# A change to a kernel

A Trainium2 kernel in Tile. Each change is traced through the code before it is run; then its result is given, and at the end why.

## The inputs

From the reference program:

~~~python
D_MODEL = 1024
BATCH = 1
SEQ = 2048
DEPTH = 2
DEC_BATCH = 1
DEC_SEQ = 512
PAST_LEN = 128
HEAD_DIM = 64
N_HEADS = D_MODEL // HEAD_DIM
N_KV_HEADS = N_HEADS // 4
GROUP = N_HEADS // N_KV_HEADS
ATTN_WIDTH = N_HEADS * HEAD_DIM
KV_WIDTH = N_KV_HEADS * HEAD_DIM
ATTN_IN_WIDTH = 2 * ATTN_WIDTH + 2 * KV_WIDTH
WINDOW = 128
BLOCK = 128
NUM_BUCKETS = 32
MAX_DISTANCE = 128
N_FGROUPS = 4
FGROUP_CH = D_MODEL // N_FGROUPS
FOURIER_WIDTH = D_MODEL
RMS_EPS = 1e-6
N_MIXERS = 2
N_ATTN_LAYERS = (DEPTH + 1) // 2
N_FOURIER_LAYERS = DEPTH // 2
kernel_name = "hybrid_window_gqa_fnet_encoder"
_drawn_inputs = setup_inputs
def setup_inputs(seed: int = 0) -> dict:
    key = jax.random.key(seed)
    ks = jax.random.split(key, 12)
    f32 = jnp.float32
    return {
        "x_prompt": jax.random.normal(ks[0], (BATCH, SEQ, D_MODEL), f32),
        "x_sample": jax.random.normal(ks[1], (DEC_BATCH, DEC_SEQ, D_MODEL), f32),
        "rel_bias": 0.5 * jax.random.normal(ks[2], (NUM_BUCKETS, N_HEADS), f32),
        "attn_norm": 1.0 + 0.02 * jax.random.normal(ks[3], (N_ATTN_LAYERS, D_MODEL), f32),
        "attn_w_in": jax.random.normal(ks[4], (N_ATTN_LAYERS, D_MODEL, ATTN_IN_WIDTH), f32) * D_MODEL ** -0.5,
        "attn_w_out": jax.random.normal(ks[5], (N_ATTN_LAYERS, ATTN_WIDTH, D_MODEL), f32) * ATTN_WIDTH ** -0.5,
        "attn_sink": 0.5 * jax.random.normal(ks[6], (N_ATTN_LAYERS, N_HEADS), f32),
        "fourier_norm": 1.0 + 0.02 * jax.random.normal(ks[7], (N_FOURIER_LAYERS, D_MODEL), f32),
        "fourier_w_gate": jax.random.normal(ks[8], (N_FOURIER_LAYERS, D_MODEL, FOURIER_WIDTH), f32) * D_MODEL ** -0.5,
        "fourier_w_out": jax.random.normal(ks[9], (N_FOURIER_LAYERS, FOURIER_WIDTH, D_MODEL), f32) * FOURIER_WIDTH ** -0.5,
        "final_norm": 1.0 + 0.02 * jax.random.normal(ks[10], (D_MODEL,), f32),
    }
def setup_inputs(seed=0):
    import zlib
    import numpy as np
    out = dict(_drawn_inputs(seed))
    spreads = {}
    factors = {'attn_norm': 8.0, 'attn_sink': 8.0, 'fourier_norm': 36.032, 'final_norm': 8.532}
    for name, (base, spread) in spreads.items():
        noise = np.random.default_rng([zlib.crc32(name.encode()), seed]).standard_normal(out[name].shape)
        drawn = base * np.exp(spread * noise) if base else spread * noise
        out[name] = __import__('jax').numpy.asarray(drawn.astype(out[name].dtype))
    for name, factor in factors.items():
        out[name] = (out[name] * factor).astype(out[name].dtype)
    return out
~~~

## The kernel

This version passes the check below.

~~~python
import math
from contextlib import ExitStack
import concourse.bass as bass
from concourse import mybir
from concourse.masks import make_identity
from concourse._compat import with_exitstack
F32 = mybir.dt.float32
F32R = mybir.dt.float32r
BF16 = mybir.dt.bfloat16
I32 = mybir.dt.int32
AF = mybir.ActivationFunctionType
ALU = mybir.AluOpType
PSUM = bass.MemoryType.PSUM
ISSUE = mybir.DependencyInfo(mybir.DependencyClass.NoSync, mybir.DependencyReason.DATA)
DRAM = bass.MemoryType.DRAM
P = 128
D = 1024
SEQ = 2048
DEC = 512
T = SEQ + DEC
KD = D // P
NH = 16
HD = 64
EPS = 1e-6
WARM = 12
LAG = 3
AVLAG = 2
BIG = 1.0e30
LINE = 512
LATE = (0, 8, 9, 10, 11, 12)
CH = 512
CHUNKS = [(2048, SEQ, T), (0, 0, SEQ), (512, 0, SEQ), (1024, 0, SEQ), (1536, 0, SEQ)]
def f32(ap):
    return ap.bitcast(F32)
@with_exitstack
def encoder(
    ctx, tc, x, xT, w_in, w_out, rel_bias, sink, g0, onehot, w_gate, w_fout, g1, gf, chan, tabs, mirror, y_prompt, y_sample
):
    nc = tc.nc
    PE, ACT, DVE, POOL, SP = nc.tensor, nc.scalar, nc.vector, nc.gpsimd, nc.sync
    cpool = ctx.enter_context(tc.tile_pool(name="cpool", bufs=1))
    main = ctx.enter_context(tc.tile_pool(name="main", bufs=1))
    wstack = ctx.enter_context(ExitStack())
    wp = wstack.enter_context(tc.tile_pool(name="wp", bufs=1, side="right"))
    dram = ctx.enter_context(tc.tile_pool(name="dram", bufs=1, space=DRAM))
    psum = ctx.enter_context(tc.tile_pool(name="psum", bufs=6, space=PSUM))
    ident = cpool.tile([P, P], F32, name="ident")
    make_identity(nc, ident)
    ones = cpool.tile([P, P], F32, name="ones")
    DVE.memset(ones, 1.0)
    mhalf = cpool.tile([P, 8], F32, name="mhalf")
    POOL.memset(mhalf, -0.5)
    g0s = cpool.tile([P, KD], F32, name="g0s")
    SP.dma_start(g0s, g0.rearrange("(k p) -> p k", p=P))
    x1d = dram.tile([T, D], F32, name="x1d")
    s2d = [dram.tile([n, D], F32, name=f"s2d{i}") for i, n in enumerate((SEQ, DEC))]
    odd = dram.tile([4, 2, P, D], F32, name="odd")
    gsd = dram.tile([4, P, D], F32, name="gsd")
    wsd = [dram.tile([P, 2, D], F32R, name=f"wsd{i}") for i in range(28)]
    def bank(name):
        return psum.tile([P, 512], F32, tag="bank", name=name)
    def inv_rms(ss, n, name):
        inv = main.tile([P, 8], F32, tag="inv", bufs=2, name=name)
        DVE.tensor_scalar(inv[:, :n], ss[:, :n], 1.0 / D, EPS, ALU.mult, ALU.add)
        POOL.tensor_tensor(inv[:, :n], inv[:, :n], mhalf[:, :n], ALU.pow)
        return inv
    def matmul3(out, a, b, start, stop, w=None):
        PE.matmul(out, a[0], b[0], start=start, stop=False)
        PE.matmul(out, a[0], b[1], start=False, stop=False)
        PE.matmul(out, a[1], b[0], start=False, stop=stop)
    def load_w(c, n, name, lo_engine=None, late=None):
        w = wp.tile([P, 2, D], F32R, align_bytes=LINE, tag="w", bufs=4, name=f"w{name}")
        if c:
            SP.dma_start(f32(w), f32(wsd[n]))
            return w[:, 0], w[:, 1]
        w32 = stage[late is not None or n > 19 or n in (6, 7, 18, 19)](f"w32{name}")
        load = SP.dma_start(w32, w_in[n] if n < 20 else w_out[(n - 20) // 4, (n - 20) % 4])
        if late:
            after(load, late)
        ACT.copy(w[:, 0], w32)
        if lo_engine is None:
            for i in range(4):
                cs = slice(i * 256, i * 256 + 256)
                POOL.tensor_tensor(w[:, 1, cs], w32[:, cs], f32(w[:, 0, cs]), ALU.subtract)
        else:
            lo_engine.tensor_tensor(w[:, 1], w32, f32(w[:, 0]), ALU.subtract)
        if late or n not in LATE:
            (SP if lo_engine else POOL).dma_start(f32(wsd[n]), f32(w))
        return w[:, 0], w[:, 1]
    stage = []
    def after(ins, anchor):
        if anchor is not None:
            tc.add_manual_dep(ins.ins, anchor.ins.name, ISSUE, reason="issue order")
    def attention_phase():
        with ExitStack() as es:
            ap = es.enter_context(tc.tile_pool(name="attn", bufs=1))
            spsum = es.enter_context(tc.tile_pool(name="spsum", bufs=1, space=PSUM))
            stage.append(lambda name: wp.tile([P, D], F32, align_bytes=LINE, tag="uT", bufs=8, name=name))
            stage.append(lambda name: ap.tile([P, D], F32, tag="x", bufs=3, name=name))
            def stats(c):
                tok, lo_t, hi_t = CHUNKS[c]
                nt = min(640, hi_t - tok) // P
                ss = main.tile([P, 8], F32, tag="ss", bufs=2, name=f"ss{c}")
                def one(i):
                    xt = ap.tile([P, D], F32, tag="x", bufs=3, name=f"xs{c}_{i}")
                    after(SP.dma_start(xt, x[tok + i * P : tok + (i + 1) * P, :]), last_exp[0])
                    sq = ACT.activation(xt, xt, AF.Square, accum_out=ss[:, i : i + 1])
                    after(sq, last_exp[0])
                return [lambda i=i: one(i) for i in range(nt)] + [lambda: inv_rms(ss, nt, f"inv{c}")]
            def spread(c, inv):
                tok, lo_t, hi_t = CHUNKS[c]
                nt = min(640, hi_t - tok) // P
                invb = ap.tile([P, 640], F32, tag="invb", name=f"invb{c}")
                for i0 in range(0, nt, 4):
                    m = min(4, nt - i0)
                    ps = bank(f"ib{c}_{i0}")
                    dg = ap.tile([P, 4, P], F32, tag="tmp", bufs=2, name=f"dg{c}_{i0}")
                    DVE.tensor_tensor(
                        dg[:, :m], ident.unsqueeze(1).to_broadcast([P, m, P]),
                        inv[:, i0 : i0 + m].unsqueeze(2).to_broadcast([P, m, P]), ALU.mult,
                    )
                    PE.matmul(ps[:, : m * P], ones, dg[:, :m].rearrange("p i q -> p (i q)"), start=True, stop=True)
                    ACT.copy(invb[:, i0 * P : (i0 + m) * P], ps[:, : m * P])
                return invb
            def make_h(c, invb):
                tok, lo_t, hi_t = CHUNKS[c]
                n = min(640, hi_t - tok)
                hs, halo = [], []
                for k in range(KD):
                    if invb is None:
                        if k % 2 == 0:
                            xk2 = wp.tile([P, 2, CH], F32, align_bytes=LINE, tag="uT", bufs=8, name=f"xk{c}_{k}")
                        xk = xk2[:, k % 2]
                    else:
                        xk = ap.tile([P, 640], F32, tag="xk", bufs=2, name=f"xk{c}_{k}")
                    SP.dma_start(xk[:, :n], xT[k * P : (k + 1) * P, tok : tok + n])
                    if invb is not None:
                        after(POOL.tensor_tensor(xk[:, :n], xk[:, :n], invb[:, :n], ALU.mult), last_evac[0])
                    h = main.tile([P, 2, CH], F32R, align_bytes=LINE, tag="hT", bufs=8, name=f"h{c}_{k}")
                    gk = g0s[:, k : k + 1]
                    ACT.activation(h[:, 0, :], xk[:, :CH], AF.Copy, scale=gk)
                    DVE.scalar_tensor_tensor(h[:, 1, :], xk[:, :CH], gk, f32(h[:, 0, :]), ALU.mult, ALU.subtract)
                    hs.append((h[:, 0], h[:, 1]))
                    if n > CH:
                        if k % 4 == 0:
                            hl = wp.tile([P, 4, 2, P], F32R, align_bytes=LINE, tag="uT", bufs=8, name=f"hl{c}_{k}")
                        ACT.activation(hl[:, k % 4, 0], xk[:, CH:], AF.Copy, scale=gk)
                        DVE.scalar_tensor_tensor(
                            hl[:, k % 4, 1], xk[:, CH:], gk, f32(hl[:, k % 4, 0]), ALU.mult, ALU.subtract
                        )
                        halo.append((hl[:, k % 4, 0], hl[:, k % 4, 1]))
                return hs, halo
            idle = ap.tile([P, 512], BF16, tag="s", bufs=2, name="idle")
            DVE.memset(idle, 0.0)
            ps = bank("idle")
            for i in range(WARM):
                PE.matmul(ps, idle[:, :P], idle, start=True, stop=True)
            early = [load_w(0, 8, "k0_0", DVE)]
            hs, halo = make_h(0, None)
            early.append(load_w(0, 9, "k0_1", DVE))
            def bias_rows():
                rowd = dram.tile([NH, 512], F32, name="rowd")
                rb = ap.tile([33, NH], F32, tag="tmp", bufs=2, name="rb")
                DVE.memset(rb[32:33], 1.0)
                SP.dma_start(rb[:32], rel_bias)
                oh = ap.tile([33, 512], F32, tag="s", bufs=2, name="oh")
                SP.dma_start(oh, onehot)
                bp = bank("bp")
                PE.matmul(bp[:NH], rb, oh, start=True, stop=True)
                brow = ap.tile([NH, 512], F32, tag="tmp", bufs=2, name="brow")
                DVE.tensor_copy(brow, bp[:NH])
                SP.dma_start(rowd, brow)
                sk = ap.tile([P, NH], F32, tag="sk", name="sk")
                SP.dma_start(sk, bass.AP(sink.tensor, sink.offset, [[0, P], [1, NH]]))
                DVE.tensor_scalar(sk, sk, -1.0, None, ALU.mult)
                return rowd, sk
            spt = []
            for i in range(2):
                s = spsum.tile([P, 512], F32, name=f"spt{i}")
                DVE.memset(s, 0.0)
                spt.append(s)
            kall = ap.tile([P, 4, 2, 768], F32R, align_bytes=LINE, name="kwin")
            kwin = [kall[:, g] for g in range(4)]
            vblk = {}
            nS = [0]
            last_exp, last_evac = [None], [None]
            def scaled(ps, invb, name):
                if invb is not None:
                    DVE.tensor_tensor(ps, ps, invb[:, :CH], ALU.mult)
                return ps
            def kv_proj(c, hs, halo, norms=None, early=None):
                tok, lo_t, hi_t = CHUNKS[c]
                first = tok == lo_t
                own0 = 0 if first else P
                n = CH - own0
                if not first:
                    for g in range(4):
                        DVE.tensor_copy(kwin[g][:, :, 0:256], f32(kwin[g][:, :, 512:768]))
                inv = invb = None
                def evac_k(t, ps, n, wc):
                    ps = scaled(ps, invb, f"k{t}")
                    for j in range(2):
                        kw = kwin[2 * t + j]
                        sp = ps[j * 64 : j * 64 + 64, :n]
                        cs = slice(wc, wc + n)
                        for rows in (slice(0, 64), slice(64, 128)):
                            ACT.copy(kw[rows, 0, cs], sp)
                            DVE.tensor_tensor(kw[rows, 1, cs], sp, f32(kw[rows, 0, cs]), ALU.subtract)
                wk = early or [load_w(c, 8 + t, f"k{c}_{t}", DVE) for t in range(2)]
                def wslice(w, k, c0, n):
                    hi, lo = w[k // 4]
                    ks = slice((k % 4) * 256 + c0, (k % 4) * 256 + c0 + n)
                    return hi[:, ks], lo[:, ks]
                def cols(h, c0, n):
                    return h[0][:, c0 : c0 + n], h[1][:, c0 : c0 + n]
                kps = [bank(f"kp{c}_{t}")[:, :n] for t in range(2)]
                for k in range(KD):
                    for t in range(2):
                        matmul3(kps[t], wslice(wk, k, t * P, P), cols(hs[k], own0, n), k == 0, k == KD - 1)
                if halo:
                    ps = bank(f"kh{c}")[:, :256]
                    for k in range(KD):
                        matmul3(ps, halo[k], wslice(wk, k, 0, 256), k == 0, k == KD - 1)
                    kh = ap.tile([P, 256], F32, tag="tmp", bufs=2, name=f"kh{c}")
                    ACT.copy(kh, ps)
                wv = []
                if norms is not None:
                    wv.append(load_w(c, 10, f"v{c}_0", DVE))
                    inv = norms()
                else:
                    for t in range(2):
                        evac_k(t, kps[t], n, own0 + P)
                wv += [load_w(c, 10 + t, f"v{c}_{t}", DVE) for t in range(len(wv), 2)]
                blocks = [(hs, own0 + i * P, (tok + own0) // P + i) for i in range(n // P)]
                if halo:
                    blocks.append((halo, 0, tok // P + 4))
                for i0 in range(0, len(blocks), 4):
                    group = blocks[i0 : i0 + 4]
                    ps = [bank(f"vp{c}_{i0}_{i}")[:, :256] for i in range(len(group))]
                    for k in range(KD):
                        for i, (src, c0, b) in enumerate(group):
                            matmul3(ps[i], cols(src[k], c0, P), wslice(wv, k, 0, 256), k == 0, k == KD - 1)
                    for i, (src, c0, b) in enumerate(group):
                        v = ap.tile([P, 4, 2, HD], F32R, align_bytes=LINE, tag="v", bufs=6, name=f"v{c}_{b}")
                        vp = ps[i].rearrange("p (g d) -> p g d", g=4)
                        sc = 0.5
                        if inv is not None:
                            sc = ap.tile([P, 1], F32, tag="vsc", bufs=2, name=f"vsc{c}_{b}")
                            DVE.tensor_scalar(sc, inv[:, i : i + 1], 0.5, None, ALU.mult)
                        ACT.activation(v[:, :, 0, :], vp, AF.Copy, scale=sc)
                        DVE.scalar_tensor_tensor(v[:, :, 1, :], vp, sc, f32(v[:, :, 0, :]), ALU.mult, ALU.subtract)
                        vblk[b] = v
                if norms is not None:
                    invb = spread(c, inv)
                    for t in range(2):
                        evac_k(t, kps[t], n, own0 + P)
                if halo:
                    pt = bank(f"kht{c}")[:, :256]
                    for t in range(2):
                        PE.transpose(pt[:, t * P : t * P + P], kh[:, t * P : t * P + P], ident)
                        evac_k(t, pt[:, t * P : t * P + P], P, CH + P)
                return invb
            def qg_proj(c, p, hs, res, invb=None):
                steps = []
                st = {}
                def load():
                    st["q"] = load_w(c, p, f"q{c}_{p}", None if p else DVE)
                    st["g"] = load_w(c, 12 + p, f"g{c}_{p}", None if p else DVE)
                def mm(which, k):
                    if k == 0:
                        st["ps" + which] = bank(f"{which}p{c}_{p}")
                    ks = slice(k * P, (k + 1) * P)
                    w = st[which]
                    matmul3(st["ps" + which], (w[0][:, ks], w[1][:, ks]), hs[k], k == 0, k == KD - 1)
                def evac_q():
                    ps = scaled(st["psq"], invb, f"q{p}")
                    qab = ap.tile([P, 2, CH], F32R, align_bytes=LINE, tag="qab", bufs=2, name=f"qab{c}_{p}")
                    qa, qb = qab[:, 0], qab[:, 1]
                    ACT.activation(qa[0:64], ps[0:64], AF.Copy, scale=-0.125)
                    DVE.scalar_tensor_tensor(qa[64:128], ps[0:64], -0.125, f32(qa[0:64]), ALU.mult, ALU.subtract)
                    ACT.activation(qb[64:128], ps[64:128], AF.Copy, scale=-0.125)
                    DVE.scalar_tensor_tensor(qb[0:64], ps[64:128], -0.125, f32(qb[64:128]), ALU.mult, ALU.subtract)
                    res["q"] = (qa, qb)
                def evac_g():
                    ps = scaled(st["psg"], invb, f"g{p}")
                    th = ap.tile([P, CH], F32, tag="tmp", bufs=2, name=f"th{c}_{p}")
                    ACT.activation(th, ps, AF.Tanh, scale=0.5)
                    s = ap.tile([P, CH], F32, tag="s", bufs=2, name=f"s{c}_{p}")
                    DVE.scalar_tensor_tensor(s, th, 1.0, ps, ALU.add, ALU.mult)
                    res["s"] = s
                steps.append(load)
                for k in range(KD):
                    steps.append(lambda k=k: mm("q", k))
                steps.append(evac_q)
                for k in range(KD):
                    steps.append(lambda k=k: mm("g", k))
                steps.append(evac_g)
                return steps
            def attention(c, p, res, uTs):
                tok, lo_t, hi_t = CHUNKS[c]
                g = p // 2
                st = {}
                def start():
                    bt = ap.tile([P, 2, 386], F32, tag="bias", bufs=2, name=f"b{c}_{p}")
                    SP.dma_start(
                        bt[:, :, 1:385],
                        bass.AP(rowd.tensor, rowd.offset + p * 1024, [[1, P], [512, 2], [1, 384]]),
                    )
                    DVE.tensor_copy(bt[:, :, 0], sk[:, 2 * p : 2 * p + 2])
                    DVE.tensor_copy(bt[:, :, 385], sk[:, 2 * p : 2 * p + 2])
                    st["bias"] = bt
                    uT = wp.tile([P, 2, CH], F32R, align_bytes=LINE, tag="uT", bufs=8, name=f"uT{c}_{p}")
                    uTs.append((uT[:, 0], uT[:, 1]))
                    st["uT"] = uT
                def span(b):
                    gb = tok // P + b
                    k0 = 1 if tok + b * P == lo_t else 0
                    k1 = 2 if tok + (b + 1) * P == hi_t else 3
                    return gb, k0, k1
                def scores(b, j):
                    gb, k0, k1 = span(b)
                    q = res["q"][j][:, b * P : (b + 1) * P]
                    ps = spt[nS[0] % 2]
                    nS[0] += 1
                    for part in range(2):
                        PE.matmul(
                            ps[:, 2 + k0 * P : 2 + k1 * P],
                            q,
                            kwin[g][:, part, b * P + k0 * P : b * P + k1 * P],
                            start=part == 0,
                            stop=part == 1,
                        )
                    e0, e1 = (1 + k0 * P, 386) if k1 == 3 else (0, 1 + k1 * P)
                    n = e1 - e0
                    s = ap.tile([P, 388], F32, tag="S", bufs=LAG + 2, name=f"S{c}_{p}_{b}_{j}")
                    mn, den = s[:, 386:387], s[:, 387:388]
                    DVE.tensor_tensor_reduce(
                        out=s[:, e0:e1], in0=ps[:, 1 + e0 : 1 + e1], in1=st["bias"][:, j, 386 - e1 : 386 - e0][:, ::-1],
                        scale=1.0, scalar=3.0e38, op0=ALU.add, op1=ALU.min, accum_out=mn,
                    )
                    last_exp[0] = ACT.activation(
                        s[:, e0:e1], s[:, e0:e1], AF.Exp, bias=mn, scale=-1.0, accum_out=den
                    )
                    DVE.reciprocal(den, den)
                    ks = slice(1 + k0 * P, 1 + k1 * P)
                    DVE.tensor_scalar(s[:, ks], s[:, ks], den, None, ALU.mult)
                    st[b, j] = s
                def transp(b, j):
                    gb, k0, k1 = span(b)
                    s = st.pop((b, j))
                    if j == 0:
                        st["pt", b] = ap.tile([P, 2, 3, 2, P], F32R, align_bytes=LINE, tag="pt", bufs=2, name=f"pts{c}_{p}_{b}")
                    hi, lo = (st["pt", b][:, i] for i in range(2))
                    ps = bank(f"pt{c}_{p}_{b}_{j}").rearrange("p (k q) -> p k q", q=P)
                    for kb in range(k0, k1):
                        PE.transpose(ps[:, kb, :], s[:, 1 + kb * P : 1 + (kb + 1) * P], ident)
                    ACT.copy(hi[:, k0:k1, j, :], ps[:, k0:k1, :])
                    DVE.tensor_tensor(lo[:, k0:k1, j, :], ps[:, k0:k1, :], f32(hi[:, k0:k1, j, :]), ALU.subtract)
                def av(b):
                    gb, k0, k1 = span(b)
                    pts = st.pop(("pt", b))
                    hi, lo = (pts[:, i] for i in range(2))
                    if b % 2 == 0:
                        st["av"] = bank(f"av{c}_{p}_{b}")
                    out = st["av"][:, (b % 2) * 256 : (b % 2) * 256 + 256]
                    for kb in range(k0, k1):
                        v = vblk[gb - 1 + kb][:, g].rearrange("p a d -> p (a d)")
                        for part, pt in enumerate((hi, lo)):
                            PE.matmul(
                                out, v, pt[:, kb].rearrange("p h q -> p (h q)"),
                                start=kb == k0 and part == 0, stop=kb == k1 - 1 and part == 1,
                            )
                def out_evac(b):
                    ps = st["av"].rearrange("p (b h q) -> p b h q", b=2, h=2)
                    t2 = ap.tile([64, 2, 2, P], F32, tag="t2", bufs=1, name=f"t2{c}_{p}_{b}")
                    last_evac[0] = ACT.copy(t2, ps[64:128])
                    o = ap.tile([P, 2, P], F32, tag="o", bufs=2, name=f"o{c}_{p}_{b}")
                    for j in range(2):
                        DVE.tensor_tensor(o[64 * j : 64 * j + 64], ps[0:64, :, j], t2[:, :, j], ALU.add)
                    cs = slice((b - 1) * P, (b + 1) * P)
                    of = o.rearrange("p b q -> p (b q)")
                    eng = DVE if p == 7 and b == 3 else POOL
                    eng.tensor_tensor(of, of, res["s"][:, cs], ALU.mult)
                    uT = st["uT"]
                    ACT.copy(uT[:, 0, cs], of)
                    eng.tensor_tensor(uT[:, 1, cs], of, f32(uT[:, 0, cs]), ALU.subtract)
                return start, scores, transp, av, out_evac
            def out_proj(c, uTs):
                tok = CHUNKS[c][0]
                steps = []
                st = {}
                def mm(half, k):
                    if k == 0:
                        st["ps"] = [bank(f"op{c}_{half}_{i}") for i in range(4)]
                    if k % 2 == 0:
                        st["w"] = load_w(c, 20 + half * 4 + k // 2, f"o{c}_{half}_{k}")
                    hi, lo = st["w"]
                    ws = slice((k % 2) * 512, (k % 2) * 512 + 512)
                    for i in range(4):
                        cs = slice(i * P, (i + 1) * P)
                        a = (uTs[k][0][:, cs], uTs[k][1][:, cs])
                        matmul3(st["ps"][i], a, (hi[:, ws], lo[:, ws]), k == 0, k == KD - 1)
                def evac(half):
                    for i in range(4):
                        rows = slice(tok + i * P, tok + (i + 1) * P)
                        cols = slice(half * 512, half * 512 + 512)
                        xt = main.tile([P, 512], F32, tag="xr", bufs=3, name=f"xr{c}_{half}_{i}")
                        SP.dma_start(xt, x[rows, cols])
                        DVE.tensor_tensor(xt, xt, st["ps"][i], ALU.add)
                        SP.dma_start(x1d[rows, cols], xt)
                for half in range(2):
                    for k in range(KD):
                        steps.append(lambda half=half, k=k: mm(half, k))
                    steps.append(lambda half=half: evac(half))
                return steps
            HB = [(b, j) for b in range(4) for j in range(2)]
            tail = []
            bias = []
            def first_norms():
                bias.extend(bias_rows())
                return [s() for s in stats(0)][-1]
            for c in range(len(CHUNKS)):
                if c:
                    hs, halo = make_h(c, invb)
                for s in tail:
                    s()
                if c:
                    invb0 = kv_proj(c, hs, halo)
                else:
                    invb0 = kv_proj(c, hs, halo, first_norms, early)
                rowd, sk = bias
                uTs = []
                res = [{} for p in range(8)]
                at = [attention(c, p, res[p], uTs) for p in range(8)]
                for s in qg_proj(c, 0, hs, res[0], invb0):
                    s()
                at[0][0]()
                fill = []
                for i in range(64 + LAG + AVLAG):
                    p, n = divmod(i, 8)
                    if n == 0 and i < 64:
                        if p < 7:
                            fill = qg_proj(c, p + 1, hs, res[p + 1], invb0)
                            fill.pop(0)()
                            at[p + 1][0]()
                            if i == 0 and c == 0:
                                for s in fill[:8]:
                                    s()
                                fill = fill[8:]
                        else:
                            op = out_proj(c, uTs)
                            fill, rest, tail = op[:4], op[4:7], op[7:]
                    if c + 1 < len(CHUNKS):
                        if i == 24:
                            norm_steps = stats(c + 1)
                        if i >= 28 and i % 4 == 0 and norm_steps:
                            inv = norm_steps.pop(0)()
                        elif i == 56:
                            invb = spread(c + 1, inv)
                    if c == 0 and i % 8 == 3 and 2 <= p < 8:
                        load_w(0, LATE[p - 2], f"late{p}", late=last_exp[0])
                    if i < 64:
                        at[p][1](*HB[n])
                    k = i - LAG
                    if 0 <= k < 64:
                        at[k // 8][2](*HB[k % 8])
                    if i < 64:
                        m = len(fill) * (n + 1) // 8 - len(fill) * n // 8
                        todo = fill[len(fill) * n // 8 :][:m]
                        for s in todo[: m // 2]:
                            s()
                    k -= AVLAG
                    if 0 <= k < 64 and k % 2 == 1:
                        b = k % 8 // 2
                        at[k // 8][3](b)
                        if b % 2 == 1:
                            at[k // 8][4](b)
                    if i < 64:
                        for s in todo[m // 2 :]:
                            s()
                    elif rest:
                        rest.pop(0)()
            return tail
    def fourier_phase(tail):
        with ExitStack() as es:
            fp = es.enter_context(tc.tile_pool(name="four", bufs=1, reuse_waits="tile"))
            psum2 = es.enter_context(tc.tile_pool(name="psum2", bufs=2, space=PSUM, reuse_waits="tile"))
            gb = fp.tile([P, D], F32, tag="gb", bufs=1, name="g1b")
            SP.dma_start(gb, bass.AP(g1.tensor, g1.offset, [[0, P], [1, D]]))
            mir = fp.tile([P, 120], I32, name="mir")[:, :8]
            SP.dma_start(mir, mirror)
            ch = fp.tile([P, 2, 2, 256], F32R, tag="tab", bufs=2, name="chan_sb")
            POOL.dma_start(ch, chan)
            def zt(name):
                return zp.tile([P, D], F32, tag="Z", bufs=14, name=name)
            def load_res(w, name, stage):
                res, steps = [], []
                def load(half, k2):
                    w32 = stage(f"w32{name}{half}_{k2}")
                    SP.dma_start(w32, w[half, k2])
                    for kk in range(2):
                        t = fp.tile([P, 2, 512], F32R, align_bytes=LINE, tag="wres", bufs=16, name=f"wr{name}{half}_{k2}_{kk}")
                        src = w32[:, kk * 512 : kk * 512 + 512]
                        ACT.copy(t[:, 0], src)
                        DVE.tensor_tensor(t[:, 1], src, f32(t[:, 0]), ALU.subtract)
                        res.append((t[:, 0], t[:, 1]))
                for half in range(2):
                    for k2 in range(4):
                        steps.append(lambda half=half, k2=k2: load(half, k2))
                return res, steps
            def split_T(src, name, flip=False):
                out = []
                for hf in range(2):
                    ps = bank(f"tr{name}_{hf}")
                    for k in range(4):
                        c0 = (hf * 4 + k) * P
                        PE.transpose(ps[:, k * P : (k + 1) * P], src[:, c0 : c0 + P], ident)
                    t = main.tile([P, 2, 512], F32R, align_bytes=LINE, tag="hT", bufs=8, name=f"tT{name}_{hf}")
                    src4 = ps.rearrange("p (k q) -> p k q", k=4)
                    if flip:
                        src4 = src4[:, :, ::-1]
                    hi, lo = (t[:, i].rearrange("p (k q) -> p k q", k=4) for i in range(2))
                    ACT.copy(hi, src4)
                    DVE.tensor_tensor(lo, src4, f32(hi), ALU.subtract)
                    for k in range(4):
                        out.append((t[:, 0, k * P : (k + 1) * P], t[:, 1, k * P : (k + 1) * P]))
                return out
            def sumsq(src, name):
                ss = main.tile([P, 8], F32, tag="ss", bufs=2, name=f"ss{name}")
                junk = fp.tile([P, D], BF16, tag="junk", bufs=1, name=f"jk{name}")
                ACT.activation(junk, src, AF.Square, accum_out=ss[:, 0:1])
                return inv_rms(ss, 1, f"inv{name}")
            def norm_T(t):
                xt = fp.tile([P, D], F32, tag="x", bufs=3, name=f"x1_{t}")
                SP.dma_start(xt, x1d[t * P : (t + 1) * P, :])
                inv = sumsq(xt, f"b{t}")
                DVE.scalar_tensor_tensor(xt, xt, inv[:, 0:1], gb, ALU.mult, ALU.mult)
                return split_T(xt, f"b{t}")
            def channel_dft(t, hT, zscale):
                z = zt(f"z{t}")
                for hf in range(2):
                    ps = bank(f"z{t}_{hf}")
                    for gg in range(2):
                        for kk in range(2):
                            matmul3(
                                ps[:, gg * 256 : gg * 256 + 256], hT[hf * 4 + gg * 2 + kk],
                                (ch[:, kk, 0], ch[:, kk, 1]), kk == 0, kk == 1,
                            )
                    ACT.activation(z[:, hf * 512 : hf * 512 + 512], ps, AF.Copy, scale=zscale)
                return z
            def gate(t, hT, halves=(0, 1)):
                for half in halves:
                    ps = psum2.tile([P, 512], F32, tag="acc", name=f"gp{t}_{half}")
                    for k in range(KD):
                        matmul3(ps, hT[k], wg[half * KD + k], k == 0, k == KD - 1)
                    th = main.tile([P, 512], F32, tag="xr", bufs=3, name=f"gt{t}_{half}")
                    ACT.activation(th, ps, AF.Tanh, scale=0.5)
                    DVE.scalar_tensor_tensor(th, th, 1.0, ps, ALU.add, ALU.mult)
                    dst, t0 = (s2d[0], t) if t < SEQ // P else (s2d[1], t - SEQ // P)
                    SP.dma_start(dst[t0 * P : (t0 + 1) * P, half * 512 : half * 512 + 512], th)
            def tt(out, a, b, op):
                DVE.tensor_tensor(out, a, b, op)
            def radix4(z, name):
                e, f = zt(f"e{name}"), zt(f"f{name}")
                tt(e, z[0], z[2], ALU.add)
                tt(z[0], z[0], z[2], ALU.subtract)
                tt(f, z[1], z[3], ALU.add)
                tt(z[1], z[1], z[3], ALU.subtract)
                w2 = zt(f"w{name}")
                tt(w2, e, f, ALU.subtract)
                tt(e, e, f, ALU.add)
                return e, w2, z[0], z[1]
            def s2_tile(name):
                return fp.tile([P, D], F32, tag="s2", bufs=3, name=name)
            def x_tile(name):
                return fp.tile([P, D], F32, tag="x", bufs=3, name=name)
            order = [[16, 17, 18, 19]] + [[a, a + 4, a + 8, a + 12] for a in range(4)]
            ahead = []
            wg, loads = load_res(w_gate, "g", s2_tile)
            for i, s in enumerate(tail):
                s()
                if i in (4, 6):
                    ahead.append(norm_T(order[0][len(ahead)]))
                if i >= 2 and loads:
                    loads.pop(0)()
            for s in loads:
                s()
            wstack.close()
            zp = es.enter_context(tc.tile_pool(name="zp", bufs=1, side="right", reuse_waits="tile"))
            todo = [t for tiles in order for t in tiles][2:]
            parts = []
            pend = []
            for gi, tiles in enumerate(order):
                zs = []
                for t in tiles:
                    hT = ahead.pop(0)
                    if todo:
                        ahead.append(norm_T(todo.pop(0)))
                    zs.append(channel_dft(t, hT, 1.0 if gi == 0 else 0.5))
                    pend.append((t, hT))
                    if len(pend) > (3 if gi == 4 else 1):
                        gate(*pend.pop(0))
                r = radix4(zs, f"r{gi}")
                if gi == 0:
                    for i in range(4):
                        SP.dma_start(gsd[i], r[i])
                else:
                    parts.append(r[:2])
                    for i in range(2):
                        SP.dma_start(odd[gi - 1, i], r[2 + i])
            gfb = fp.tile([P, D], F32, tag="gb", bufs=1, name="gfb")
            SP.dma_start(gfb, bass.AP(gf.tensor, gf.offset, [[0, P], [1, D]]))
            def rows(ap, r):
                return bass.AP(ap.tensor, ap.offset + r[0] * D, [[r[1] * D, P], [1, D]])
            def position(name, tab, gr, gs, tiles):
                s2s = []
                for r in tiles:
                    s2 = s2_tile(f"s2{name}_{r[0]}")
                    src, off = (s2d[0], 0) if r[0] < SEQ else (s2d[1], SEQ)
                    if r[2] is None:
                        SP.dma_start(s2, rows(src, (r[0] - off, r[1])))
                    else:
                        at = bass.IndirectOffsetOnAxis(ap=mir[:, r[2] : r[2] + 1], axis=0)
                        POOL.indirect_dma_start(s2, None, src, at)
                    s2s.append(s2)
                tb = fp.tile([P, 6, P], F32R, tag="tab", bufs=2, name=f"tb{name}")
                POOL.dma_start(tb.rearrange("p a c -> p (a c)"), tabs[tab])
                cs, sn, ns = [(tb[:, 2 * i], tb[:, 2 * i + 1]) for i in range(3)]
                bp = bank(f"B{name}")
                asb = main.tile([P, 4, P], F32, tag="xr", bufs=3, name=f"as{name}")
                us = [zp.tile([P, D], F32, tag="u", bufs=2, name=f"u{name}_{i}") for i in range(len(tiles))]
                for hf in range(2):
                    parts = []
                    for i, g in enumerate((gr, gs)):
                        if g is not None:
                            t = main.tile([P, 2, 512], F32R, align_bytes=LINE, tag="hT", bufs=8, name=f"g{name}_{hf}_{i}")
                            gv = g[:, hf * 512 : hf * 512 + 512]
                            ACT.copy(t[:, 0], gv)
                            DVE.tensor_tensor(t[:, 1], gv, f32(t[:, 0]), ALU.subtract)
                            parts.append(t)
                    def acc(out, tabs, c0, n):
                        for i, (w, t) in enumerate(zip(tabs, parts)):
                            v = [
                                t[:, part].rearrange("p (g c) -> p g c", g=2)[:, :, c0 : c0 + n]
                                for part in range(2)
                            ]
                            matmul3(out, w, v, i == 0, i == len(parts) - 1)
                    a = bank(f"A{name}_{hf}")[:, :260].rearrange("p (g c) -> p g c", g=2)
                    acc(a, (cs, ns), 0, 130)
                    b = bp[:, hf * 256 : hf * 256 + 256].rearrange("p (g c) -> p g c", g=2)
                    acc(b, (sn, cs), P, P)
                    sa = asb[:, 2 * hf : 2 * hf + 2]
                    ACT.copy(sa, a[:, :, 0:P])
                    for i, u in enumerate(us):
                        uv = u.rearrange("p (g c) -> p g c", g=4)[:, 2 * hf : 2 * hf + 2]
                        ops = (ALU.subtract, ALU.add) if i == 0 else (ALU.add, ALU.subtract)
                        ACT.copy(uv[:, :, 0 : P + 1], a[:, :, 0 : P + 1])
                        DVE.tensor_tensor(uv[:, :, 1:P], sa[:, :, 1:P], b[:, :, 1:P], ops[0])
                        DVE.tensor_tensor(uv[:, :, P + 1 : 256], sa[:, :, 1:P], b[:, :, 1:P], ops[1])
                for u, s2 in zip(us, s2s):
                    DVE.tensor_tensor(u, u, s2, ALU.mult)
                return list(zip(us, tiles))
            def finish(uT, r, last=False):
                r0 = r[0]
                dst, off = (y_prompt, 0) if r0 < SEQ else (y_sample, SEQ)
                out = rows(dst, (r0 - off, r[1]))
                if last:
                    ss = main.tile([P, 8], F32, tag="ss", bufs=2, name="ssl")
                    junk = fp.tile([P, D], BF16, tag="junk", bufs=1, name="jkl")
                x2 = fp.tile([P, D], F32, tag="x", bufs=3, name=f"x2_{r0}")
                SP.dma_start(x2, rows(x1d, r))
                for half in range(2):
                    ps = psum2.tile([P, 512], F32, tag="acc", name=f"fo{r0}_{half}")
                    for k in range(KD):
                        matmul3(ps, uT[k], wo[half * KD + k], k == 0, k == KD - 1)
                    xs = x2[:, half * 512 : half * 512 + 512]
                    DVE.tensor_tensor(xs, xs, ps, ALU.add)
                    if last:
                        ACT.activation(junk[:, :512], xs, AF.Square, accum_out=ss[:, half : half + 1])
                if last:
                    DVE.tensor_tensor(ss[:, 0:1], ss[:, 0:1], ss[:, 1:2], ALU.add)
                    inv = inv_rms(ss, 1, "invl")
                    for half in range(2):
                        hs = slice(half * 512, half * 512 + 512)
                        DVE.scalar_tensor_tensor(x2[:, hs], x2[:, hs], inv[:, 0:1], gfb[:, hs], ALU.mult, ALU.mult)
                        (SP, ACT)[half].dma_start(out[:, hs], x2[:, hs])
                    return
                inv = sumsq(x2, f"f{r0}")
                DVE.scalar_tensor_tensor(x2, x2, inv[:, 0:1], gfb, ALU.mult, ALU.mult)
                SP.dma_start(out, x2)
            def pair(k1, R, base):
                if k1 == 0 or 2 * k1 == R:
                    return [(base + k1, R, None)]
                return [(base + k1, R, None), (base + R - k1, R, k1 if R == 16 else 0)]
            last_gates, pend = pend, []
            def step(*positions):
                new = [t for p in positions for t in position(*p)]
                if pend:
                    finish(*pend.pop(0))
                new = [(split_T(u, f"u{r[0]}", r[2] is not None), r) for u, r in new]
                for f in pend:
                    finish(*f)
                pend[:] = new
            def sample(k1, ids):
                gl = []
                for i in ids:
                    g = zt(f"gl{i}")
                    SP.dma_start(g, gsd[i])
                    gl.append(g)
                return f"s{k1}", 4 * k1, gl[0], gl[1] if len(gl) > 1 else None, pair(k1, 4, SEQ)
            first = position(*sample(1, (2, 3)))
            for half in range(2):
                for t, hT in last_gates:
                    gate(t, hT, (half,))
            wo, loads = load_res(w_fout, "f", x_tile)
            for s in loads:
                s()
            pend += [(split_T(u, f"u{r[0]}", r[2] is not None), r) for u, r in first]
            step(sample(0, (0,)), sample(2, (1,)))
            G = {}
            w0, w2 = ([parts[a][i] for a in range(4)] for i in range(2))
            A, S = ALU.add, ALU.subtract
            def pm(a, b, name):
                n = zt(name)
                tt(n, a, b, A)
                tt(a, a, b, S)
                return n, a
            def emit(*ks):
                step(*((f"p{k1}", k1, *G[k1], pair(k1, 16, 0)) for k1 in ks))
            e, g4r = pm(w0[0], w0[2], "e0")
            f, g4s = pm(w0[1], w0[3], "f0")
            r0, r8 = pm(e, f, "r0")
            G[0], G[8], G[4] = (r0, None), (r8, None), (g4r, g4s)
            emit(0, 8)
            c2 = math.sqrt(0.5)
            sm, df = pm(w2[1], w2[3], "sm")
            g2r = zt("g2r")
            DVE.scalar_tensor_tensor(g2r, df, c2, w2[0], ALU.mult, A)
            DVE.scalar_tensor_tensor(w2[0], df, -c2, w2[0], ALU.mult, A)
            g2s = zt("g2s")
            DVE.scalar_tensor_tensor(g2s, sm, c2, w2[2], ALU.mult, A)
            DVE.scalar_tensor_tensor(w2[2], sm, c2, w2[2], ALU.mult, S)
            G[2], G[6] = (g2r, g2s), (w2[0], w2[2])
            emit(4)
            pc, qs = [], []
            for a in range(4):
                for i, l in enumerate((pc, qs)):
                    t = zt(f"od{a}_{i}")
                    SP.dma_start(t, odd[a, i])
                    l.append(t)
            tcs, tsn = [pc[0]], [qs[0]]
            for a in range(1, 4):
                ca, sa = math.cos(math.pi * a / 8), math.sin(math.pi * a / 8)
                tmp = zt(f"tm{a}")
                ACT.mul(tmp, qs[a], sa)
                c_ = zt(f"tc{a}")
                DVE.scalar_tensor_tensor(c_, pc[a], ca, tmp, ALU.mult, S)
                ACT.mul(tmp, pc[a], sa)
                DVE.scalar_tensor_tensor(qs[a], qs[a], ca, tmp, ALU.mult, A)
                tcs.append(c_)
                tsn.append(qs[a])
            emit(2)
            e0c, e1c = pm(tcs[0], tcs[2], "e0c")
            o0c, o1c = pm(tcs[1], tcs[3], "o0c")
            e0s, e1s = pm(tsn[0], tsn[2], "e0s")
            o0s, o1s = pm(tsn[1], tsn[3], "o0s")
            g1r, g7r = pm(e0c, o0c, "g1r")
            g1s, g7s = pm(o0s, e0s, "g1s")
            g3r, g5r = pm(e1c, o1s, "g3r")
            g5s, g3s = pm(o1c, e1s, "g5s")
            G[1], G[7], G[3], G[5] = (g1r, g1s), (g7r, g7s), (g3r, g3s), (g5r, g5s)
            for k1 in (6, 1, 7, 3, 5):
                emit(k1)
            for i, f in enumerate(pend):
                finish(*f, last=i == len(pend) - 1)
    fourier_phase(attention_phase())
def bucket(rel):
    import numpy as np
    half, exact = 16, 8
    n = np.abs(rel)
    big = exact + (np.log(np.maximum(n, 1) / exact) / math.log(128 / exact) * (half - exact)).astype(np.int32)
    return (rel > 0) * half + np.where(n < exact, n, np.minimum(big, half - 1))
def constants():
    import numpy as np
    r = 255 - np.arange(512)
    inside = np.abs(r) <= 128
    onehot = np.zeros((33, 512), np.float32)
    onehot[bucket(r)[inside], np.arange(512)[inside]] = -1.0
    onehot[32, ~inside] = BIG
    def parts(a):
        m, e = np.frexp(a)
        hi = np.ldexp(np.round(m * 4096.0) / 4096.0, e)
        return hi.astype(np.float32), (a - hi).astype(np.float32)
    c = np.arange(256)
    ang = 2.0 * np.pi * ((c[:, None] * np.where(c <= 128, c, c - 128)[None, :]) % 256) / 256.0
    f = np.where(c[None, :] <= 128, np.cos(ang), np.sin(ang)) * 2.0 ** -9.5
    chan = np.stack([h.reshape(2, P, 256) for h in parts(f)])
    chan = np.ascontiguousarray(chan.transpose(2, 1, 0, 3))
    n2, k2 = np.arange(P)[:, None], np.arange(P)[None, :]
    tabs = []
    for k1 in range(9):
        th = 2.0 * np.pi * ((n2 * (k1 + 16 * k2)) % SEQ) / SEQ
        cs, sn = parts(np.cos(th)), parts(np.sin(th))
        tabs.append(np.concatenate([cs[0], cs[1], sn[0], sn[1], -sn[0], -sn[1]], axis=1))
    p = np.arange(P)
    mirror = np.stack([3 + 4 * (127 - p)] + [16 - k1 + 16 * (127 - p) for k1 in range(1, 8)], axis=1)
    return onehot, chan, np.stack(tabs), mirror.astype(np.int32)
def layout(x_prompt, x_sample, rel_bias, attn_norm, attn_w_in, attn_w_out, attn_sink,
           fourier_norm, fourier_w_gate, fourier_w_out, final_norm):
    import numpy as np
    onehot, chan, tabs, mirror = constants()
    x = np.concatenate([x_prompt[0], x_sample[0]], axis=0)
    w = attn_w_in[0]
    def cols(a):
        return a.reshape(KD, P, -1, P).transpose(2, 1, 0, 3).reshape(-1, P, D)
    def wide(a):
        return a.reshape(2, 4, P, 256).transpose(0, 2, 1, 3).reshape(2, P, D)
    w_in = np.concatenate([cols(w[:, :1024]), wide(w[:, 1024:1280]), wide(w[:, 1280:1536]), cols(w[:, 1536:])], axis=0)
    def halves(a):
        return a.reshape(4, 2, P, 2, 512).transpose(3, 0, 2, 1, 4).reshape(2, 4, P, D)
    j = np.arange(256)
    perm = (np.arange(0, D, 256)[:, None] + np.where(j <= 128, j, 384 - j)[None, :]).reshape(-1)
    return {
        "x": x, "xT": x.T, "w_in": w_in, "w_out": halves(attn_w_out[0]), "rel_bias": rel_bias,
        "sink": attn_sink[0], "g0": attn_norm[0], "onehot": onehot,
        "w_gate": halves(fourier_w_gate[0][:, perm]), "w_fout": halves(fourier_w_out[0][perm]),
        "g1": fourier_norm[0], "gf": final_norm, "chan": chan, "tabs": tabs, "mirror": mirror,
    }
_OUTS = [((SEQ, D), 'float32'), ((DEC, D), 'float32')]
def kernel(**inputs):
    import numpy as _np
    import concourse.bacc as _bacc
    import concourse.tile as _tile
    from concourse import mybir as _mybir
    from concourse.bass_utils import run_bass_kernel_spmd as _run
    nc = _bacc.Bacc("TRN2", target_bir_lowering=False, num_devices=1)
    arrays, args = {}, []
    for name, a in layout(**{k: _np.asarray(v) for k, v in inputs.items()}).items():
        a = _np.ascontiguousarray(a)
        arrays[f"in_{name}_dram"] = a
        args.append(nc.dram_tensor(f"in_{name}_dram", a.shape, _mybir.dt.from_np(a.dtype), kind="ExternalInput").ap())
    for i, (shape, dtype) in enumerate(_OUTS):
        dt = _mybir.dt.from_np(_np.dtype(dtype))
        args.append(nc.dram_tensor(f"out_{i}_dram", shape, dt, kind="ExternalOutput").ap())
    with _tile.TileContext(nc) as tc:
        encoder(tc, *args)
    r = _run(nc, [arrays], core_ids=[0])
    got = [r.results[0][f"out_{i}_dram"] for i in range(len(_OUTS))]
    return got[0].reshape(1, SEQ, D), got[1].reshape(1, DEC, D)
~~~

## The check

Each version is built for the chip and then run in the instruction-level simulator with its race detector on. The run must end, and the outputs must be finite and agree with the reference within bounds. A version can fail by a data race, a semaphore race, a deadlock, NaN or inf, wrong values, a read of memory that it has not written, or a refusal by the build. The simulator fills memory that was never written with NaN and refuses most reads of bytes that still belong to an earlier tile. Tile gives a tile its slot at its first write; tiles of one tag take their slots in the order in which the code first writes them, while other ready work may be reordered; a deadlock over slots is found when the kernel is built. The race detector takes semaphore waits and drains, with what follows from them, as order. Queue order serves between TensorE's matmuls and transposes, except in the row-tile case below; on another engine it does not order a compute instruction's write after an earlier compute instruction's read, whatever the distance. It also counts as data races, when nothing orders them, two engines on one PSUM bank and 32-partition quadrant, reads included; two matmuls from different row tiles of one tiling mode into one bank and quadrant; and two Pool instructions in which different Q7 cores both read or both write the same 16 partitions, the cores being counted from each operand's start partition. A wait on an engine's compute instruction covers its earlier compute instructions. Most reads of SBUF or PSUM bytes last written under another tensor's name are refused, padding included.

## Change 1, to the kernel above

~~~diff
--- before.py
+++ after.py
@@ -96,13 +96,13 @@
             ap = es.enter_context(tc.tile_pool(name="attn", bufs=1))
             spsum = es.enter_context(tc.tile_pool(name="spsum", bufs=1, space=PSUM))
             stage.append(lambda name: wp.tile([P, D], F32, align_bytes=LINE, tag="uT", bufs=8, name=name))
-            stage.append(lambda name: ap.tile([P, D], F32, tag="x", bufs=3, name=name))
+            stage.append(lambda name: ap.tile([P, D], F32, tag="x", bufs=4, name=name))
             def stats(c):
                 tok, lo_t, hi_t = CHUNKS[c]
                 nt = min(640, hi_t - tok) // P
                 ss = main.tile([P, 8], F32, tag="ss", bufs=2, name=f"ss{c}")
                 def one(i):
-                    xt = ap.tile([P, D], F32, tag="x", bufs=3, name=f"xs{c}_{i}")
+                    xt = ap.tile([P, D], F32, tag="x", bufs=4, name=f"xs{c}_{i}")
                     after(SP.dma_start(xt, x[tok + i * P : tok + (i + 1) * P, :]), last_exp[0])
                     sq = ACT.activation(xt, xt, AF.Square, accum_out=ss[:, i : i + 1])
                     after(sq, last_exp[0])
@@ -132,7 +132,7 @@
                             xk2 = wp.tile([P, 2, CH], F32, align_bytes=LINE, tag="uT", bufs=8, name=f"xk{c}_{k}")
                         xk = xk2[:, k % 2]
                     else:
-                        xk = ap.tile([P, 640], F32, tag="xk", bufs=2, name=f"xk{c}_{k}")
+                        xk = ap.tile([P, D], F32, tag="x", bufs=4, name=f"xk{c}_{k}")[:, :640]
                     SP.dma_start(xk[:, :n], xT[k * P : (k + 1) * P, tok : tok + n])
                     if invb is not None:
                         after(POOL.tensor_tensor(xk[:, :n], xk[:, :n], invb[:, :n], ALU.mult), last_evac[0])
@@ -420,10 +420,12 @@
                 bias.extend(bias_rows())
                 return [s() for s in stats(0)][-1]
             for c in range(len(CHUNKS)):
-                if c:
+                if c > 1:
                     hs, halo = make_h(c, invb)
                 for s in tail:
                     s()
+                if c == 1:
+                    hs, halo = make_h(c, invb)
                 if c:
                     invb0 = kv_proj(c, hs, halo)
                 else:
@@ -457,8 +459,8 @@
                             inv = norm_steps.pop(0)()
                         elif i == 56:
                             invb = spread(c + 1, inv)
-                    if c == 0 and i % 8 == 3 and 2 <= p < 8:
-                        load_w(0, LATE[p - 2], f"late{p}", late=last_exp[0])
+                    if c == 0 and i % 8 == 3 and 1 <= p < 7:
+                        load_w(0, LATE[p - 1], f"late{p}", late=last_exp[0])
                     if i < 64:
                         at[p][1](*HB[n])
                     k = i - LAG
@@ -530,9 +532,9 @@
                 junk = fp.tile([P, D], BF16, tag="junk", bufs=1, name=f"jk{name}")
                 ACT.activation(junk, src, AF.Square, accum_out=ss[:, 0:1])
                 return inv_rms(ss, 1, f"inv{name}")
-            def norm_T(t):
+            def norm_T(t, queue=SP):
                 xt = fp.tile([P, D], F32, tag="x", bufs=3, name=f"x1_{t}")
-                SP.dma_start(xt, x1d[t * P : (t + 1) * P, :])
+                queue.dma_start(xt, x1d[t * P : (t + 1) * P, :])
                 inv = sumsq(xt, f"b{t}")
                 DVE.scalar_tensor_tensor(xt, xt, inv[:, 0:1], gb, ALU.mult, ALU.mult)
                 return split_T(xt, f"b{t}")
@@ -580,7 +582,7 @@
             for i, s in enumerate(tail):
                 s()
                 if i in (4, 6):
-                    ahead.append(norm_T(order[0][len(ahead)]))
+                    ahead.append(norm_T(order[0][len(ahead)], ACT))
                 if i >= 2 and loads:
                     loads.pop(0)()
             for s in loads:
~~~

### Trace

1. The hunks in order.
- `stage[1]` and `stats`: tag `x` of pool `attn` goes from 3 to 4 slots of [P, 1024] fp32.
- `make_h`: for c ≥ 1, `xk` leaves tag `xk` (2 slots of 640 fp32) and becomes `[:, :640]` of a tag `x` tile.
- Chunk loop: for c = 1, `make_h` is written after `tail`; for c > 1 it still comes before.
- Late loads: p runs over 1..6 with `LATE[p - 1]`, so they come at i = 11, 19, 27, 35, 43, 51. Tags `x` and `w` and DRAM tiles `wsd` are touched.
- `norm_T` gains `queue`; the two calls inside the tail loop pass `ACT`. Fourier `x` tag and `x1d` are touched.

2. Space. Before: 3 × 4096 + 2 × 2560 = 17408 bytes per partition. After: 4 × 4096 = 16384. The pool shrinks by 1024, a multiple of LINE = 512. All three users of the tag in this pool say `bufs=4`. The Fourier pool's `x` is another pool with 3, untouched. There is no space problem.

3. Shapes of the new `xk`. The DMA writes `xk[:, :n]`, with n = 640 for c = 1..3 and n = 512 for c = 4 (2048 − 1536). The readers are `xk[:, :CH]` and, only when `n > CH`, `xk[:, CH:]`. Does the wider tile make the latter 512 columns? No: `xk` is already the 640-column view, so `CH:` gives 128, matching `hl[:, k % 4, 0]`. At c = 4 columns 512..639 are unwritten but unread. `POOL.tensor_tensor` works on SBUF fp32 in place from partition 0, over `:n` only, and every core keeps its own 16 partitions.

4. Deadlock question at c > 1: `make_h` is written before the tail, and `hl` sits in tag `uT` (8 slots), all held by the previous chunk's eight uTs until the tail's matmuls. At c = 2, xk0 is loaded, h0 is written, and hl0 waits for a uT slot. So xk0..xk3 can fill all four `x` slots and stay there. Does the tail need an `x` slot? The tail belongs to chunk 1, so `load_w` takes `if c: SP.dma_start(f32(w), f32(wsd[n]))` and returns before the staging tile. Its evacuation uses `xr` in `main`, its weights use `w`, its PSUM tiles are already allotted. None is `x`, `uT` or `hT`. The tail can run ahead as other ready work, the uTs are freed, and hl0 proceeds. The same holds for c = 3. At c = 4 there is no hl.

5. The same question at c = 1. The tail is chunk 0's, so each `load_w(0, 20 + ...)` stages through `stage[True]`, tag `x`. With `make_h` first, xk0..xk3 would hold all four slots behind hl0, and the tail's w32 would queue after them: a cycle. The change writes `for s in tail: s()` first, then `if c == 1: hs, halo = make_h(c, invb)`. The w32 tiles then precede the xk tiles in the tag, and hl0 follows all the tail matmuls. The cycle does not form.

6. Values used by the moved call. `invb` was set at i = 56 of chunk 0 by `spread(1, inv)`; the tail calls never rebind it, and `invb0` is a separate name. Tag `invb` has one slot: chunk 0's tile from `kv_proj` is last read by the p = 7 evac at i = 55, before the write at 56. Chunk 1's is read in `make_h(1)` and replaced at i = 56 of chunk 1. `last_evac[0]` is set by then, at p = 7, b = 3, so the issue edge points backwards in the code. h tiles in `hT`: chunk 0's are last read by the same projections, and the tail reads only uTs.

7. Late loads, tag `w`, 4 slots. First writes run q1, g1 (i = 0), q2, g2 (i = 8), late1 (i = 11), q3, g3 (i = 16), late2 (i = 19). late1 needs one of q1, g1: their matmuls are all written within i = 0..7. q3 takes the other. g3 needs q2 or late1: q2's matmuls lie in i = 8..15, and late1's last read is its store to `wsd[0]`. Middle trip, i = 35: q5, g5 live, late4 reuses one already consumed. Last trip, i = 51: q7, g7 live, late6; then out_proj weights from i = 57, when q7 and g7 have been used. Each holder is released by work written earlier.

8. Late loads, tag `x`. `late is not None` selects `stage[1]`; `last_exp[0]` is set since i = 0. At i = 40 and 48 the loads of 6, 18, 7, 19 also take `x`, and `stats(1)` takes it at i = 28..44. Could an `x` tile be held while waiting for something behind it in the tag? A w32 waits only for its `w` slot, whose earlier tiles were staged from earlier `x` or `uT` tiles. A stats tile is read by one Square. The `after` edges point to earlier exponentials. No cycle.

9. Are all six late weights stored before chunk 1 reads them? `LATE[0..5]` = 0, 8, 9, 10, 11, 12 are all covered for p = 1..6. Index 6 never occurs. The store to `wsd[n]` and the later load share a DRAM tile, so Tile orders them. Names `wlate1`..`wlate6` are distinct. The uT tag is unaffected, since late tiles never use it.

10. `norm_T(..., ACT)` for t = 16 and 17. A plain copy issued from ScalarE is HWDGE, and the Trainium skill's DMA page allows SP and ACT for it; no cast or accumulation occurs, both sides being F32. The source rows 2048..2303 of `x1d` were written by chunk 0's SP DMAs. Different issuing queues give no completion order, so a semaphore is needed: `x1d` is a Tile tile, and its write-then-read dependence is tracked whichever engine issues. The destination slot may overlay old `attn` bytes; `reuse_waits="tile"` leaves those waits to Tile. Reader `sumsq` on ACT waits for the DMA likewise. The next users of the slot, SP loads, follow the transposes that read xt.

11. Attention-pool lifetime: chunk 4's tail runs after `ap` closes, but with c = 4 `load_w` never stages, so no closed pool is used.

12. Weighing. The riskiest new access is `xk` sharing tag `x` with the staging tiles while `hl` waits on `uT`. It is closed at c = 1 by `make_h` coming after the tail, and at c > 1 by the early return of `load_w`. The arithmetic is unaltered. What remains is a chance that slot ordering in the builder behaves otherwise; the forecast is a pass.

Verdict before the run: it passes the check (chance of passing: 90 in 100).

### Result

The version passed the check. It also gave the right result on a Trainium2 chip.

## Why change 1 passed

A near version deadlocked:

~~~text
DeadlockException: Deadlock detected!
Tile xk1_4_2460 (needed by I-2461, InstDMACopy from kernel.py::136) is waiting for a slot of tag 'x' of pool 'attn' (bufs=4); all of that tag's slots are held by xk1_0_2427, xk1_1_2436, xk1_2_2444, xk1_3_2452.
Tile b1_2_3165 (needed by I-3167, InstTensorCopy from kernel.py::309) is waiting for a slot of tag 'bias' of pool 'attn' (bufs=2); all of that tag's slots are held by b1_0_2996, b1_1_3005.
Tile hl1_0_2433 (needed by I-2434, InstActivation from kernel.py::147) is waiting for a slot of tag 'uT' of pool 'wp' (bufs=8); all of that tag's slots are held by uT0_0_494, uT0_1_517, uT0_2_693, uT0_3_928, uT0_4_1163, uT0_5_1402, uT0_6_1643, uT0_7_1884.
[cut]
~~~

From that version to this one:

~~~diff
--- before.py
+++ after.py
@@ -421,8 +421,10 @@
                 return [s() for s in stats(0)][-1]
             for c in range(len(CHUNKS)):
-                if c:
+                if c > 1:
                     hs, halo = make_h(c, invb)
                 for s in tail:
                     s()
+                if c == 1:
+                    hs, halo = make_h(c, invb)
                 if c:
                     invb0 = kv_proj(c, hs, halo)
~~~

The tightest place is the boundary between chunks 0 and 1. `make_h` now draws `xk` from tag `x` (4 slots). Each early `xk` stays held until `ACT.activation(hl[:, k % 4, 0], xk[:, CH:], ...)` has read it, and `hl` needs a `uT` slot. All eight are held by chunk 0's uTs, which only the tail's matmuls release. That tail calls `load_w(0, 20 + ...)`, which stages through `stage[1]`, also tag `x`.

The near version wrote `make_h` first under `if c:`. Its message shows this: `xk1_4` waits while `xk1_0`, `xk1_1`, `xk1_2` and `xk1_3` hold all of `x`, and `hl1_0` waits for `uT` held by `uT0_0` to `uT0_7`. The missing link is likely a tail `w32` queued behind `xk1_4`; the cut message does not name it.

In this version `if c == 1: hs, halo = make_h(c, invb)` follows `for s in tail: s()`. The staging tiles therefore come first in the tag and the uTs drain. For c > 1 the old order is safe, because `if c: SP.dma_start(f32(w), f32(wsd[n]))` returns before any staging tile.

The deciding rule is the stated one: tiles of one tag take slots in the order of their first writes. The message confirms the full slots.

The trace in hindsight. The forecast was right. Step 5 decided it, deriving the same cycle that the near version's message shows, with step 4 separating c > 1 through the early return. One statement in step 4 is false: the tail's PSUM tiles are not all allotted beforehand. The tail is `op[7:]`, so it contains `mm(1, 0)`, which draws four new `bank` tiles when `k == 0`. This does not change the conclusion, because `make_h` draws no `bank` tile and so cannot hold the ones that the tail needs. The counts hold: 12288 + 5120 = 17408 bytes against 16384, n = 640 for c = 1 to 3 and 512 for c = 4, late loads at i = 11, 19, 27, 35, 43, 51, and rows 2048 to 2303 for `norm_T` on ACT.

Step 10 rested partly on how the builder treats `reuse_waits="tile"`, which is not printed. The pass settles that doubt for the checker, as it does the slot doubts of steps 7 and 8. The chip run separately gave the right result.

To carry over. When a tile is moved into a tag that another stage also uses for staging, check whether its holders wait on a second tag whose release depends on work that needs a later slot of the first. Check it separately for the iteration that stages and for those that return early.
